# A change to a kernel

A Trainium2 kernel in raw Bass. Each change is traced through the code before it is run; then its result is given, and at the end why.

## The inputs

From the reference program:

~~~python
D_MODEL = 1024
BATCH = 1
SEQ = 1024
DEPTH = 1
DEC_BATCH = 8
DEC_SEQ = 4
PAST_LEN = 8192
PAGE_SIZE = 128
HEAD_DIM = 64
D_A = D_MODEL // 2
N_HEADS_A = D_A // HEAD_DIM
DILATED_PATTERNS = ((128, 1), (512, 4), (2048, 16))
MAX_WINDOW = max(w for w, _ in DILATED_PATTERNS)
BAND_BLOCK = 128
POOL_WINDOWS = (2, 4, 8, 16)
N_POOL_GROUPS = len(POOL_WINDOWS)
D_B = D_MODEL // 4
POOL_GROUP_DIM = D_B // N_POOL_GROUPS
POOL_BUF = max(POOL_WINDOWS) - 1
D_C = D_MODEL // 4
N_HEADS_C = D_C // HEAD_DIM
N_MEM = 256
D_MIX = D_A + D_B + D_C
D_IN = 3 * D_A + D_B + D_C
SPLITS = (D_A, 2 * D_A, 3 * D_A, 3 * D_A + D_B)
N_EXPERT_GROUPS = 4
EXPERTS_PER_GROUP = 8
TOP_K_INNER = 2
D_EXPERT = D_MODEL // 4
DN_ALPHA = (2.0 * DEPTH) ** 0.25
DN_BETA = (8.0 * DEPTH) ** -0.25
LN_EPS = 1e-5
ATTN_SCALE = HEAD_DIM ** -0.5
kernel_name = "hymba_dilated_pool_hmoe_step"
~~~

The reference program's inputs, by name, type and shape:

~~~text
x_prompt: float32 [1, 1024, 1024]
x_sample: float32 [8, 4, 1024]
cache_win_k: float32 [1, 8, 2048, 8, 64]
cache_win_v: float32 [1, 8, 2048, 8, 64]
state_pool: float32 [1, 8, 15, 256]
cache_mem_k: float32 [1, 8, 256, 4, 64]
cache_mem_v: float32 [1, 8, 256, 4, 64]
mem_prompt: float32 [1, 256, 1024]
w_in: float32 [1, 1024, 2048]
w_mem_kv: float32 [1, 1024, 512]
w_pool: float32 [1, 4, 64, 64]
pool_scale: float32 [1, 256]
w_o: float32 [1, 1024, 1024]
ln1_g: float32 [1, 1024]
ln1_b: float32 [1, 1024]
ln2_g: float32 [1, 1024]
ln2_b: float32 [1, 1024]
w_r1: float32 [1, 1024, 4]
b_r1: float32 [1, 4]
w_r2: float32 [1, 4, 1024, 8]
b_r2: float32 [1, 4, 8]
w_gate: float32 [1, 4, 8, 1024, 256]
w_up: float32 [1, 4, 8, 1024, 256]
w_down: float32 [1, 4, 8, 256, 1024]
~~~

## The kernel

This version passes the check below. Parts that the changes do not touch are left out, as marked.

~~~python
from contextlib import ExitStack
import concourse.bass as bass
# ... lines 3 to 8 stand in the diff
AX = mybir.AxisListType
P = 128
D = 1024
KT = D // P
SEQ = 1024
DB, DT = 8, 4
SMP = DB * DT
TOK = SEQ + SMP
CH = SEQ // P + 1
HD = 64
HA, HC = 8, 4
D_A, D_B, D_C = 512, 256, 256
N_MEM = 256
WB = 2048
PB = 15
PATTERNS = ((128, 1), (512, 4), (2048, 16))
NG, EPG = 4, 8
NE = NG * EPG
DE = 256
ALPHA = 2.0 ** 0.25
EPS = 1e-5
QS = -(HD ** -0.5)
MASKED = 1e30
FAR = [16 * j + t for j in range((WB - 512) // 16) for t in range(DT)]
NEAR = list(range(WB - 512, WB))
ROWS = FAR + NEAR
# ... lines 35 to 40 stand in the diff
BLOCKS = NPAIR // CAP
def distance_bias(dist):
# ... lines 43 to 77 left out
        self.eng, self.sem, self.n = eng, sem, 0
# ... lines 79 to 82 left out
def build(nc, I, O):
    ctx = ExitStack()
# ... lines 85 to 91 stand in the diff
        h1_d = nc.dram_tensor("h1_d", [TOK, D], F32, kind="Internal").ap()
# ... lines 93 to 99 stand in the diff
                v = v.rearrange("p (a b c) -> p a b c", a=dims[0], b=dims[1])
            elif len(dims) == 4:
                v = v.rearrange("p (a b c d) -> p a b c d", a=dims[0], b=dims[1], c=dims[2])
            return v
        def bank(n):
            return PS[:, 512 * n:512 * n + 512]
        ident, tri, ones, iota = (CS[:, P * n:P * n + P] for n in range(4))
        pool_inv = CS[:, 4 * P:4 * P + 34].rearrange("p (a b) -> p a b", a=2)
        tok1 = CS[:, 4 * P + 34:4 * P + 34 + CH]
        valid = CS[:, 4 * P + 34 + CH:4 * P + 34 + 2 * CH]
        QT, KTT, QC, UH = at(0, 4, TOK), at(4224, 4, TOK), at(8448, 2, TOK), 16
        V = at(10560, CH, D_A)
        KM, VM = at(15168, 2, N_MEM), at(15680, 2, D_C)
        UP = at(16192, 2, UH + SEQ)
        US = at(16192 + 2 * (UH + SEQ), 2, DB, PB + DT)
# ... lines 115 to 125 stand in the diff
        PTS = at(18576 + 6 * TOK, 2, 8, P)
# ... lines 127 to 130 left out
        SBIAS = at(49808, 960)
        DG = [at(50768 + 2 * P * s, 2, P) for s in range(2)]
        KN = at(51280, 512)
        INV = at(51792, P)
# ... lines 135 to 157 stand in the diff
        BN = ST[:, 300:300 + 24].rearrange("p (c s) -> p c s", c=2)
# ... lines 159 to 166 left out
        EB = at(35365, BLOCKS).bitcast(U32)
# ... lines 168 to 183 stand in the diff
        s_rd, s_dg, s_inv = sem("s_rd"), sem("s_dg"), sem("s_inv")
# ... lines 185 to 191 stand in the diff
        s_h1d = sem("s_h1d")
# ... lines 193 to 201 left out
        s_gb2, s_ah = sem("s_gb2"), sem("s_ah")
        s_yp = [sem(f"s_yp{i}") for i in range(3)]
        s_fp, s_zero = sem("s_fp"), sem("s_zero")
        s_f, s_f1, s_fz, s_fo, s_std2, s_nr2 = (sem(n) for n in ("s_f", "s_f1", "s_fz", "s_fo", "s_std2", "s_nr2"))
# ... lines 206 to 214 left out
            return eng.If(eng.value_load(FLAG[0:1, 0:1], min_val=0, max_val=1) > 0)
# ... lines 216 to 253 stand in the diff
        unit_items = []
        for u, (kind, hp, i) in enumerate(units):
# ... lines 256 to 258 left out
        NI = len(items)
        def item_done(eng, n):
            if n % 2 == 0:
                eng.wait_ge(s_Td, n // 2 + 1)
            else:
                eng.wait_ge(s_Ta, n // 2 + 1)
        extra = {u: [] for u in range(-1, NU)}
        extra[-1] = [("knew",)]
        sample_steps = ([("pool", j) for j in range(5)] + [("ss", s) for s in range(6)] + [("st", 0, 0), ("st", 0, 1)]
                        + [("ss", 6), ("ss", 7), ("pv", 0, 0), ("pv", 0, 1), ("st", 1, 0), ("st", 1, 1)]
# ... lines 269 to 277 stand in the diff
        x_before = [sum(len(extra[w]) for w in range(-1, u)) for u in range(NU)]
        ring_user = [e for e in xlist if e[0] in ("ss", "pv", "ms", "mpv")]
        ring_no = {e: n for n, e in enumerate(ring_user)}
# ... lines 281 to 289 left out
        def load_table(sp, hp):
# ... lines 291 to 297 stand in the diff
            off = RING[n % 2]
            if e[0] == "ss":
                return [at(off, 4, 4 * KC)], [I["winkT"][e[1]].rearrange("p a n -> p a n")]
            if e[0] == "pv":
                dst = at(off, 2, 4, 512)
                to, srcs = [], []
# ... lines 304 to 317 left out
        def load_gu(sp, e, j):
            for w, d in (("w_gate", WG), ("w_up", WU)):
                src = I[w][bass.ds(e, 1)].rearrange("o (k p) n -> p (o k) n", p=P)
                sp.dma_start(d[j], src).then_inc(s_g[j], 16)
        def load_dn(sp, e, j):
            src = I["w_down"][bass.ds(e, 1)].rearrange("o (k p) n -> p (o k) n", p=P)
            sp.dma_start(WD[j], src).then_inc(s_wd[j], 16)
        def load_expert(sp, e, j):
            load_gu(sp, e, j)
            load_dn(sp, e, j)
        R0 = 13600 + 324
        RM, RMP = at(R0, CH, NE), at(R0 + 288, CH, NE)
        RE = [at(R0 + 576, CH, NE), at(R0 + 864, CH, NE)]
# ... lines 331 to 337 stand in the diff
        def transposed_out(eng, copy, n):
# ... lines 339 to 347 left out
        GS = IDF[:, 2 * NE:3 * NE]
        @block.sync
        def _(sp):
# ... lines 351 to 386 stand in the diff
                    load_table(sp, 3)
# ... lines 388 to 392 left out
                if n == 1:
                    proj_done(sp, NPROJ - 1)
                    sp.dma_start(O["kT"].rearrange("(m p) n -> p m n", p=P), KTT[:, :, 0:SEQ]).then_inc(s_store, 16)
                    sp.dma_start(O["v"].rearrange("(c p) n -> p c n", p=P), V[:, 0:CH - 1, :]).then_inc(s_store, 16)
                    sp.dma_start(O["kmT"].rearrange("(m p) n -> p m n", p=P), KM).then_inc(s_store, 16)
                    sp.dma_start(O["vm"].rearrange("(m p) n -> p m n", p=P), VM).then_inc(s_store, 16)
                    sp.dma_start(O["uT"].rearrange("(m p) n -> p m n", p=P), UP[:, :, UH + SEQ - PB:UH + SEQ]).then_inc(s_store, 16)
                    sp.wait_ge(s_state, 48)
                    sp.dma_start(O["poolT_s"], USF[:, :, DT:DT + PB]).then_inc(s_store, 16)
                    for b in range(DB):
                        sp.dma_start(O["win_v_s"][b, WB - DT:WB, :], V[DT * b:DT * b + DT, CH - 1, :]).then_inc(s_store, 16)
                    sp.wait_ge(s_xe, xnum[("knew",)] + 1)
                    for b in range(DB):
# ... lines 406 to 413 stand in the diff
            sp.wait_ge(s_store, 16 * (6 + 2 * DB))
            for v, n in (("ln1_g", 0), ("ln1_b", 1)):
                sp.dma_start(GB[:, n, :], I[v].unsqueeze(0).broadcast_to([P, D])).then_inc(s_gb, 16)
            sp.dma_start(WRT, I["w_r"].rearrange("(k p) e -> p k e", p=P)).then_inc(s_gb, 16)
            sp.dma_start(RT[:, 0:36], I["b_r"].unsqueeze(0).broadcast_to([P, 36])).then_inc(s_gb, 16)
            def store_h1(c):
                sp.wait_ge(s_h1, c + 1)
                sp.dma_start(h1_d[c * P:c * P + rows(c), :], H1[0:rows(c), c, :]).then_inc(s_h1d, 16)
            for c in range(CH):
# ... lines 423 to 438 stand in the diff
                    sp.wait_ge(s_gu, i * 4 + (j - 3))
# ... lines 440 to 442 left out
            with overflow(sp):
                sp.wait_ge(s_y, NE)
                sp.wait_ge(o_eb, 1)
                with sp.Fori(0, BLOCKS) as b:
                    e = sp.value_load(EB[0:1, bass.ds(b, 1)], min_val=0, max_val=NE - 1)
                    sp.wait_ge(o_free, b + 1)
                    for w, d in (("w_gate", WG), ("w_up", WU), ("w_down", WD)):
                        sp.dma_start(d[0], I[w][bass.ds(e, 1)].rearrange("o (k p) n -> p (o k) n", p=P)).then_inc(o_w, 16)
                sp.wait_ge(o_s, 16 * BLOCKS)
# ... lines 452 to 458 stand in the diff
            def store_y(c):
                sp.wait_ge(s_fo, c + 1)
                sp.wait_ge(s_fp, c + 1)
                sp.dma_start(O["y"][c * P:c * P + rows(c), :], RF[c % 3][0:rows(c), :]).then_inc(s_out[c % 3], 16)
            for c in range(CH):
# ... lines 464 to 467 left out
                sp.dma_start(YP[c % 3][0:rows(c), :, :], pr[c * P:c * P + rows(c), :, :]).then_inc(s_yp[c % 3], 16)
# ... lines 469 to 474 left out
            for i in range(2):
                sp.wait_ge(s_copy[i], 16 * DB * 2)
        @block.tensor
# ... lines 478 to 499 stand in the diff
            def scores(u):
# ... lines 501 to 503 left out
                if kind == "c" and units[u - 2][0] == "c":
                    pe.wait_ge(s_exp, 2 * (u - 1))
# ... lines 506 to 516 left out
            def transposes(n):
                u, blocks, _ = items[n]
# ... lines 519 to 547 left out
            def x_step(e, u):
# ... lines 549 to 582 left out
                elif e[0] == "st":
                    _, g, hf = e
# ... lines 585 to 589 left out
                elif e[0] == "pv":
                    _, g, p = e
# ... lines 592 to 627 left out
            for u in range(NU):
# ... lines 629 to 633 left out
                        values(n - 1)
# ... lines 635 to 653 stand in the diff
                m = rows(c)
# ... lines 655 to 661 left out
            def router(c):
                m = rows(c)
                if c == 0:
                    pe.wait_ge(s_gb, 64)
# ... lines 666 to 732 left out
            with overflow(pe):
                pe.wait_ge(s_yd, NE)
                pe.wait_ge(s_ya, NE)
                with pe.Fori(0, BLOCKS) as b:
# ... lines 737 to 753 left out
                    for n in range(2):
                        for f in range(2):
                            last = mm(bank(4 + n), AT[0][:, f, :], WD[0][:, f, 512 * n:512 * n + 512], f == 0, f == 1)
                    last.then_inc(o_y, 1)
            with pe.Else():
# ... lines 759 to 771 stand in the diff
                    transposed_out(act, nc.scalar.copy, n).then_inc(s_Ta, 1)
            def exps(u, s):
# ... lines 774 to 780 left out
                src = sp[:, 0:w] if kind == "w" else PS[:, score_at(u, s):score_at(u, s) + w]
                nc.scalar.activation(sp[:, 0:w], src, ACT.Exp, scale=-1.0, bias=MN[:, x:x + 1],
                                     accum_out=DEN[:, x:x + 1]).then_inc(s_exp, 1)
# ... lines 784 to 800 left out
            for u in range(NU):
# ... lines 802 to 806 left out
                for j, n in enumerate(mine):
# ... lines 808 to 810 left out
                    for s in range(2):
                        if not small and j == min(2 * s, len(mine) - 1):
# ... lines 813 to 819 stand in the diff
                    act.wait_ge(s_ht, 2 * c + hf + 1)
                    if c >= 2:
                        act.wait_ge(s_rt, c - 1)
                    nc.scalar.copy(H1T[c % 2][:, 4 * hf:4 * hf + 4, 0:m],
                                   bank(4 + hf).rearrange("p (j n) -> p j n", j=4)[:, :, 0:m]).then_inc(s_hte, 1)
            for c in range(CH):
                m = rows(c)
# ... lines 827 to 836 stand in the diff
            act.wait_ge(s_rx, 1)
# ... lines 838 to 854 left out
            def y_half(i, j, first):
# ... lines 856 to 859 left out
                nc.scalar.activation(YS[j % 2][:, 0:512], PS[:, 2048 + 1024 * (j % 2):2048 + 1024 * (j % 2) + 512], ACT.Copy,
                                     scale=GS[:, bass.ds(e, 1)]).then_inc(s_ya, 1)
# ... lines 862 to 875 left out
            with overflow(act):
                with act.Fori(0, BLOCKS) as b:
# ... lines 878 to 883 left out
                    nc.scalar.activation(YS[0][:, 0:512], bank(4), ACT.Copy, scale=OLF[:, 2:3]).then_inc(o_ya, 1)
# ... lines 885 to 894 left out
        def _(dve):
            step = Steps(dve, s_dve)
# ... lines 897 to 910 stand in the diff
                    for hp in range(4):
                        for s in range(2):
                            r = slice(64 * s, 64 * s + 64)
                            last = V_.tensor_copy(QBD[r, g, hp, :, (2 * hp + s) * DT:(2 * hp + s) * DT + DT],
                                                  QT[r, hp, SEQ + 16 * g:SEQ + 16 * g + 16].rearrange("p (b t) -> p b t", t=DT))
                for hp in range(2):
                    for s in range(2):
                        for o in range(2):
                            r = slice(64 * s, 64 * s + 64)
                            c = o * 16 + (2 * hp + s) * DT
                            last = V_.tensor_copy(QBM[r, hp, :, c:c + DT].rearrange("p (b o) t -> p b o t", o=2)[:, :, o, :],
                                                  QC[r, hp, SEQ:TOK].rearrange("p (b o t) -> p b o t", o=2, t=DT)[:, :, o, :])
                last.then_inc(s_srd, 1)
# ... lines 924 to 942 left out
            def inverse(u):
                dve.wait_ge(s_exp, 2 * u + 2)
                V_.reciprocal(RD[:, 2 * u:2 * u + 2], DEN[:, 2 * u:2 * u + 2]).then_inc(s_rd, 1)
            def o_out(u):
# ... lines 947 to 951 left out
                V_.tensor_tensor(CAT[:, hp + (0 if kind == "w" else 6), i * P:i * P + P], b[:, 0:P], INV,
                                 ALU.mult).then_inc(s_OB, 1)
            def affine2(c):
                r = RF[c % 3][0:rows(c), 0:LN_SPLIT]
# ... lines 956 to 963 stand in the diff
                V_.tensor_scalar(p[:, 0:w], p[:, 0:w], SRD[:, g:g + 1], None, ALU.mult).then_inc(s_srd, 1)
            def x_out(e):
# ... lines 966 to 968 left out
                if e[0] == "knew":
                    V_.tensor_copy(KN[0:SMP, :], bx[0:SMP, :]).then_inc(s_xe, 1)
                elif e[0] == "pool":
                    if e[1] < 4:
                        t, hf = e[1] // 2, e[1] % 2
                        V_.tensor_scalar(CAT[:, 4 + t, 512 * hf:512 * hf + 512], bx, PSC[:, t:t + 1], None, ALU.mult).then_inc(s_xe, 1)
# ... lines 975 to 991 left out
                elif e[0] == "st":
                    _, g, hf = e
# ... lines 994 to 1033 left out
            for u in range(NU):
# ... lines 1035 to 1038 left out
                for j, n in enumerate(mine):
# ... lines 1040 to 1042 left out
                    for s in range(2):
                        if u + 2 < NU and j == min(2 * s, len(mine) - 1):
# ... lines 1045 to 1055 stand in the diff
                if c == 0:
                    dve.wait_ge(s_gb, 64)
                step(V_.tensor_tensor(h, h, GB[0:rows(c), 0, :], ALU.mult))
                V_.tensor_tensor(h, h, GB[0:rows(c), 1, :], ALU.add).then_inc(s_h1, 1)
            for c in range(CH):
                m = rows(c)
                dve.wait_ge(s_mix, c + 1)
# ... lines 1063 to 1069 left out
                step(last)
                V_.bn_aggr(MV[0:m, c, 0:2], BN[0:m, 0, :]).then_inc(s_r, 1)
# ... lines 1072 to 1080 stand in the diff
            step(V_.tensor_copy(LG[0:SMP, 8, :], bank(6)[0:SMP, 288:324]))
            dve.wait_ge(s_gb, 64)
# ... lines 1083 to 1248 left out
        @block.gpsimd
# ... lines 1250 to 1256 stand in the diff
            def sums(u, a, b, n, ap):
                step(G.tensor_tensor(ap(a, 0, 1, n), ap(u, 0, 1, n), ap(u, 0, 0, n - 1), ALU.add))
# ... lines 1259 to 1261 left out
            def prompt_ap(x, t0, lo, hi):
                return x[:, t0:2, lo:hi]
# ... lines 1264 to 1284 stand in the diff
                    pool.wait_ge(s_O, u - 1)
# ... lines 1286 to 1288 left out
            pool.wait_ge(s_mix, CH)
# ... lines 1290 to 1295 left out
            def await_(sem_, count):
# ... lines 1297 to 1327 left out
            with overflow(pool):
                with pool.Fori(0, BLOCKS) as b:
# ... lines 1330 to 1336 left out
                    pool.sem_inc(o_free, 1)
            with pool.Else():
                pool.nop()
            for c in range(CH):
                r = RF[c % 3][0:rows(c), LN_SPLIT:D]
# ... lines 1342 to 1349 stand in the diff
    a = {n: np.asarray(v) for n, v in i.items()}
    x = np.concatenate([a["x_prompt"].reshape(SEQ, D), a["x_sample"].reshape(SMP, D)])
# ... lines 1352 to 1385 left out
~~~

## The check

Each version is built for the chip and then run in the instruction-level simulator with its race detector on. The run must end, and the outputs must be finite and agree with the reference within bounds. A version can fail by a data race, a semaphore race, a deadlock, NaN or inf, wrong values, a read of memory that it has not written, or a refusal by the build. The simulator fills memory that was never written with NaN and refuses most reads of bytes that still belong to an earlier tile. The race detector takes semaphore waits and drains, with what follows from them, as order. Queue order serves between TensorE's matmuls and transposes, except in the row-tile case below; on another engine it does not order a compute instruction's write after an earlier compute instruction's read, whatever the distance. It also counts as data races, when nothing orders them, two engines on one PSUM bank and 32-partition quadrant, reads included; two matmuls from different row tiles of one tiling mode into one bank and quadrant; and two Pool instructions in which different Q7 cores both read or both write the same 16 partitions, the cores being counted from each operand's start partition. A wait on an engine's compute instruction covers its earlier compute instructions. Most reads of SBUF or PSUM bytes last written under another tensor's name are refused, padding included.

## Change 1, to the kernel above

~~~diff
--- before.py
+++ after.py
@@ -3,6 +3,7 @@
 import numpy as np
 from concourse import mybir
 F32 = mybir.dt.float32
+F32R = mybir.dt.float32r
 U32 = mybir.dt.uint32
 ALU = mybir.AluOpType
 ACT = mybir.ActivationFunctionType
@@ -35,6 +36,8 @@
 NK = len(ROWS)
 KC = NK // 4
 NVT = NK // P
+ARENA = 51984
+COPIES_FIRST = 24
 CAP = 128
 LN_SPLIT = 320
 NPAIR = 2 * TOK
@@ -85,7 +88,19 @@
     with ctx:
         def sem(name):
             return ctx.enter_context(nc.semaphore(name))
-        AR = ctx.enter_context(nc.sbuf_tensor("arena", [P, 51920], F32))
+        def overlay(name, off, a, b):
+            with ExitStack() as place:
+                if off:
+                    place.enter_context(nc.sbuf_tensor(name + "_before", [P, off], F32))
+                t = place.enter_context(nc.sbuf_tensor(name, [P, a * b], F32R))
+            return t[:, :].rearrange("p (a b) -> p a b", a=a)
+        XH, XL = overlay("x_high", 27024, KT, TOK), overlay("x_low", 18576, KT, TOK)
+        WH = [overlay(f"w_high{sl}", 39568 + 8192 * sl, KT, 512) for sl in range(2)]
+        WL = [overlay(f"w_low{sl}", 35472 + 8192 * sl, KT, 512) for sl in range(2)]
+        WOH, WOL = overlay("wo_high", 0, KT, D), overlay("wo_low", 27024, KT, D)
+        CATH, CATL = overlay("cat_high", 8448, KT, TOK), overlay("cat_low", 18576, KT, TOK)
+        arenas = [(lo, hi, ctx.enter_context(nc.sbuf_tensor(name, [P, hi - lo], F32))) for name, lo, hi in
+                  (("front", 0, 18576), ("middle", 18576, 27024), ("back", 27024, ARENA))]
         PS = ctx.enter_context(nc.psum_tensor("psum", [P, 8 * 512], F32))
         CS = ctx.enter_context(nc.sbuf_tensor("consts", [P, 4 * P + 34 + 2 * CH], F32))
         ST = ctx.enter_context(nc.sbuf_tensor("stats", [P, 420], F32))
@@ -93,7 +108,7 @@
         pair_d = nc.dram_tensor("pair_d", [NPAIR, D], F32, kind="Internal").ap()
         def at(off, *dims):
             n = int(np.prod(dims))
-            v = AR[:, off:off + n]
+            v, = (t[:, off - lo:off - lo + n] for lo, hi, t in arenas if lo <= off and off + n <= hi)
             if len(dims) == 2:
                 v = v.rearrange("p (a b) -> p a b", a=dims[0])
             elif len(dims) == 3:
@@ -115,11 +130,9 @@
         USF = at(16192 + 2 * (UH + SEQ), 2 * DB, PB + DT)
         SS = at(16192, 2, 960)
         CAT = at(18576, KT, TOK)
-        PA = AR[:, 18576 + 6 * TOK:18576 + 6 * TOK + 2 * (UH + SEQ)].rearrange("p (a b) -> p a b", a=2)
-        PBUF = AR[:, 18576 + 2 * TOK:18576 + 2 * TOK + 2 * (UH + SEQ)].rearrange("p (a b) -> p a b", a=2)
-        XT = at(27024, KT, TOK)
-        WR = [at(35472 + 4096 * s, KT, 512) for s in range(3)]
-        MT = at(47760, KT, N_MEM)
+        PA, PBUF = at(18576 + 6 * TOK, 2, UH + SEQ), at(18576 + 2 * TOK, 2, UH + SEQ)
+        XF, WF = at(18576, KT, TOK), [at(35472 + 8192 * s, KT, 512) for s in range(2)]
+        MT = at(39568, KT, N_MEM)
         RING = [27024, 27024 + 4096]
         SP = [at(x, 1024) for x in (35472, 36496, 37520, 38544, 41616, 42640)]
         PTB = [at(39568 + 512 * s, 4, P) for s in range(4)]
@@ -135,23 +148,24 @@
         OA = at(51280, 512)
         SA, SBF = at(27024 + 3584, 2, DB, PB + DT), at(31120 + 3584, 2, DB, PB + DT)
         WO = at(27024, KT, D)
-        XR = [at(35472 + D * s, D) for s in range(2)]
-        GB = at(37520, 2, D)
-        H1 = at(0, CH, D)
-        H1T = [at(9216 + D * s, KT, P) for s in range(2)]
-        RB = [at(11264 + D * s, D) for s in range(2)]
-        WRT = at(13312, KT, 36)
+        H1 = at(35472, CH, D)
+        GB = at(44688, 2, D)
+        XR = [at(46736 + D * s, D) for s in range(2)]
+        RB = [at(48784 + D * s, D) for s in range(2)]
+        H1T = [at(50832, KT, P), at(16896, KT, P)]
+        WRT = at(17920, KT, 36)
         LG = at(13600, CH, 36)
-        SLOT = [39568, 45712, 18576, 24720]
-        WG = [at(s, KT, DE) for s in SLOT]
-        WU = [at(s + 2048, KT, DE) for s in SLOT]
-        WD = [at(s + 4096, 2, D) for s in SLOT]
+        SLOT = [(0, 2048, 4096), (18576, 20624, 22672), (24720, 27024, 6144), (45712, 47760, 49808)]
+        WG = [at(g, KT, DE) for g, _, _ in SLOT]
+        WU = [at(u, KT, DE) for _, u, _ in SLOT]
+        WD = [at(d, 2, D) for _, _, d in SLOT]
         XG = [at(30864 + D * s, D) for s in range(2)]
         XGT = [at(32912 + D * s, KT, P) for s in range(2)]
         SIL = [at(13312 + 2048 + 256 * s, 2, P) for s in range(2)]
         AT = [at(13312 + 2560 + 256 * s, 2, P) for s in range(2)]
         YS = [at(9216 + D * s, D) for s in range(2)]
-        YP = [at(39568 + 2048 * s, 2, D) for s in range(3)]
+        GB2 = at(11264, 2, D)
+        YP = [at(off, 2, D) for off in (24720, 27024, 29072)]
         RF = [at(18576 + D * s, D) for s in range(3)]
         MN, DEN, RD = ST[:, 0:96], ST[:, 96:192], ST[:, 192:288]
         SMN, SDEN, SRD = ST[:, 288:291], ST[:, 291:294], ST[:, 294:297]
@@ -168,16 +182,16 @@
         OPOS, OVAL = at(15872 + 512, 2, CH), at(15872 + 530, 2, CH, 4)
         OLF, OLI = at(16500, 4), at(16504, 2).bitcast(U32)
         OPRE = [at(16510, NE), at(16542, NE)]
-        OTMP = at(39568 + 6144, BLOCKS, NE)
+        OTMP = at(SLOT[1][0], BLOCKS, NE)
         s_const, s_bias = sem("s_const"), sem("s_bias")
         s_xk = [sem(f"s_xk{k}") for k in range(KT)]
         s_w = [sem(f"s_w{g}") for g in range(5)]
         s_mem, s_state = sem("s_mem"), sem("s_state")
-        s_proj = sem("s_proj")
+        s_proj, s_hi, s_lo = sem("s_proj"), sem("s_hi"), sem("s_lo")
         s_pe_d, s_pe_a = sem("s_pe_d"), sem("s_pe_a")
         s_copy = [sem(f"s_copy{i}") for i in range(2)]
         s_store = sem("s_store")
-        s_halo, s_pool = sem("s_halo"), sem("s_pool")
+        s_sum, s_pool = sem("s_sum"), sem("s_pool")
         s_tb = [sem(f"s_tb{i}") for i in range(2)]
         s_ring = [sem(f"s_ring{i}") for i in range(2)]
         s_S, s_min, s_exp = sem("s_S"), sem("s_min"), sem("s_exp")
@@ -185,7 +199,8 @@
         s_T, s_Td, s_Ta, s_PV, s_O, s_OB = sem("s_T"), sem("s_Td"), sem("s_Ta"), sem("s_PV"), sem("s_O"), sem("s_OB")
         s_xp, s_xe, s_sexp, s_smin, s_srd = sem("s_xp"), sem("s_xe"), sem("s_sexp"), sem("s_smin"), sem("s_srd")
         s_dve, s_pl, s_ac = sem("s_dve"), sem("s_pl"), sem("s_ac")
-        s_wo, s_gb, s_mix, s_r = sem("s_wo"), sem("s_gb"), sem("s_mix"), sem("s_r")
+        s_wo = [sem(f"s_wo{i}") for i in range(2)]
+        s_gb, s_mix, s_r = sem("s_gb"), sem("s_mix"), sem("s_r")
         s_x = [sem(f"s_x{i}") for i in range(2)]
         s_std, s_nrm, s_z, s_h1 = sem("s_std"), sem("s_nrm"), sem("s_z"), sem("s_h1")
         s_ht, s_hte, s_rt = sem("s_ht"), sem("s_hte"), sem("s_rt")
@@ -216,38 +231,72 @@
         def rows(c):
             return P if c < CH - 1 else SMP
         W_G = {"q": 0, "k": 1, "v": 2, "u": 3, "m": 4}
-        W_SLOT = [0, 1, 2, 0, 1]
+        W_SLOT = [0, 1, 0, 1, 0]
         proj = []
-        def proj_tile(dest3, wgrp, col):
-            w = WR[W_SLOT[W_G[wgrp]]]
-            return [(d, lambda k, c=col, w=w: w[:, k, c:c + P], lambda k, a=a, n=n: XT[:, k, a:a + n], W_G[wgrp], s, P, n)
+        def parts(high, low, *ix):
+            return tuple(t[(slice(None),) + ix] for t in (high, low))
+        def proj_tile(dest3, grp, col):
+            sl = W_SLOT[W_G[grp]]
+            return [(d, lambda k, c=col, sl=sl: parts(WH[sl], WL[sl], k, slice(c, c + P)),
+                     lambda k, a=a, n=n: parts(XH, XL, k, slice(a, a + n)), W_G[grp], s, P, n)
                     for d, a, n, s in dest3]
-        for m in range(4):
-            proj += proj_tile([(QT[:, m, 0:512], 0, 512, QS), (QT[:, m, 512:1024], 512, 512, QS)], "q", m * P)
-        for m in range(4):
-            proj += proj_tile([(QT[:, m, SEQ:TOK], SEQ, SMP, QS)], "q", m * P)
-        for m in range(4):
-            proj += proj_tile([(KTT[:, m, a:a + n], a, n, 1.0) for a, n in ((0, 512), (512, 512), (SEQ, SMP))], "k", m * P)
+        W3 = TOK // 3
+        for dest, grp, scale in ((QT, "q", QS), (KTT, "k", 1.0)):
+            for m in range(4):
+                proj += proj_tile([(dest[:, m, a:a + W3], a, W3, scale) for a in range(0, TOK, W3)], grp, m * P)
         for c in range(CH):
-            proj.append((V[0:rows(c), c, :], lambda k, c=c: XT[:, k, c * P:c * P + rows(c)],
-                         lambda k: WR[2][:, k, :], W_G["v"], 1.0, rows(c), 512))
+            proj.append((V[0:rows(c), c, :], lambda k, c=c: parts(XH, XL, k, slice(c * P, c * P + rows(c))),
+                         lambda k: parts(WH[0], WL[0], k, slice(0, 512)), W_G["v"], 1.0, rows(c), 512))
         for m in range(2):
-            proj += proj_tile([(UP[:, m, UH:UH + 512], 0, 512, 1.0), (UP[:, m, UH + 512:UH + SEQ], 512, 512, 1.0),
-                               (US[:, m, :, PB:PB + DT], SEQ, SMP, 1.0)], "u", m * P)
-        n_u = len(proj)
+            proj += proj_tile([(QC[:, m, a:a + W3], a, W3, QS) for a in range(0, TOK, W3)], "u", D_B + m * P)
         for m in range(2):
-            proj += proj_tile([(QC[:, m, a:a + n], a, n, QS) for a, n in ((0, 512), (512, 512), (SEQ, SMP))], "u", D_B + m * P)
+            proj += proj_tile([(UP[:, m, UH:UH + W3], 0, W3, 1.0), (UP[:, m, UH + W3:UH + 2 * W3], W3, W3, 1.0),
+                               ((UP[:, m, UH + 2 * W3:UH + SEQ], US[:, m, :, PB:PB + DT]), 2 * W3, W3, 1.0)], "u", m * P)
         n_x = len(proj)
         for m in range(2):
-            proj.append((KM[:, m, :], lambda k, m=m: WR[1][:, k, m * P:m * P + P], lambda k: MT[:, k, :], W_G["m"], 1.0, P, N_MEM))
+            proj.append((KM[:, m, :], lambda k, m=m: WF[0][:, k, m * P:m * P + P], lambda k: MT[:, k, :], W_G["m"], 1.0, P, N_MEM))
         for m in range(2):
-            proj.append((VM[:, m, :], lambda k, m=m: MT[:, k, m * P:m * P + P], lambda k: WR[1][:, k, 256:512], W_G["m"], 1.0, P, N_MEM))
+            proj.append((VM[:, m, :], lambda k, m=m: MT[:, k, m * P:m * P + P], lambda k: WF[0][:, k, 256:512], W_G["m"], 1.0, P, N_MEM))
         NPROJ = len(proj)
         last_of = {g: max(n for n, t in enumerate(proj) if t[3] == g) for g in range(5)}
+        def proj_out(n, copy):
+            d, _, _, _, _, m, w = proj[n]
+            src = bank(n % 8)[0:m, 0:w]
+            if isinstance(d, tuple):
+                copy(d[0], src[:, 0:w - SMP])
+                return copy(d[1], src[:, w - SMP:w].rearrange("p (b t) -> p b t", t=DT))
+            return copy(d, src)
         def proj_done(eng, n):
             eng.wait_ge(s_pe_d, n // 2 + 1)
             if n >= 1:
                 eng.wait_ge(s_pe_a, (n + 1) // 2)
+        splits = []
+        for k in range(KT):
+            splits += [(s_xk[k], 32, XF[:, k, :], XH[:, k, :], XL[:, k, :]),
+                       (s_xk[k], 32, WF[0][:, k, :], WH[0][:, k, :], WL[0][:, k, :])]
+        for g in (1, 2, 3):
+            sl = W_SLOT[g]
+            splits += [(s_w[g], 16) + tuple(t[sl][:, k:k + 2, :] for t in (WF, WH, WL)) for k in range(0, KT, 2)]
+        splits_of = {0: range(0, 2 * KT), 1: range(2 * KT, 2 * KT + 4), 2: range(2 * KT + 4, 2 * KT + 8), 3: range(2 * KT + 8, 2 * KT + 12)}
+        def rounded_part(act, j):
+            load, count, full, high, _ = splits[j]
+            act.wait_ge(load, count)
+            nc.scalar.copy(high, full).then_inc(s_hi, 1)
+        def rest(dve, j):
+            _, _, full, high, low = splits[j]
+            dve.wait_ge(s_hi, j + 1)
+            nc.vector.tensor_tensor(low, full, high.bitcast(F32), ALU.subtract).then_inc(s_lo, 1)
+        def splits_after(n):
+            for g in (2, 3):
+                q = n // 2 - (last_of[g - 2] // 2 + 1)
+                if 0 <= q < 4:
+                    return [splits_of[g][q]]
+            return []
+        def wo_parts(k):
+            return WO[:, k, :], WOH[:, k, :], WOL[:, k, :]
+        def cat_parts(c):
+            return tuple(t[:, :, c * P:c * P + rows(c)] for t in (CAT, CATH, CATL))
+        WO_SPLIT_AT = {44: (0, 1), 45: (2, 3), 46: (4, 5), 47: (6, 7)}
         units = [("w", hp, i) for hp in range(4) for i in range(8)] + [("c", hp, i) for hp in range(2) for i in range(8)]
         NU = len(units)
         items = []
@@ -269,9 +318,9 @@
                         + [("pv", 0, 2), ("pv", 0, 3), ("ot", 0)] + [("pv", 1, p) for p in range(4)] + [("ot", 1)])
         for j, e in enumerate(sample_steps):
             extra[32 - len(sample_steps) + j].append(e)
-        extra[34].append(("ms",))
-        extra[36].append(("mt",))
-        extra[38].append(("mpv",))
+        extra[32].append(("ms",))
+        extra[34].append(("mt",))
+        extra[36].append(("mpv",))
         xlist = [e for u in range(-1, NU) for e in extra[u]]
         xnum = {e: n for n, e in enumerate(xlist)}
         xbank = {e: 6 + (u + 1) % 2 for u in range(-1, NU) for e in extra[u]}
@@ -291,7 +340,7 @@
             if hp >= 2:
                 sp.wait_ge(s_min, 2 * 8 * (hp - 1))
             elif hp == 0:
-                proj_done(sp, last_of[2])
+                proj_done(sp, n_x - 1)
             for s in range(2):
                 sp.dma_start(TB[hp % 2][s], I["c_table"][2 * hp + s]).then_inc(s_tb[hp % 2], 16)
         def ring_load(n, e):
@@ -331,7 +380,7 @@
         RL = at(R0 + 1152, CH, NE)
         RANK = at(17800, CH, NE)
         RX = at(R0 + 1440, CH, NE)
-        RV = AR[:, 9216:9216 + 2 * CH * 96].rearrange("p (k c n) -> p k c n", k=2, c=CH)
+        RV = at(9216, 2, CH, 96)
         OH = [at(32912 + P * s, P) for s in range(4)]
         IDX = at(34960, 3 * NE).bitcast(U32)
         IDF = at(35056, 3 * NE)
@@ -351,36 +400,33 @@
             xv = I["xT"].rearrange("(k p) n -> p k n", p=P)
             wv = I["w_in"].rearrange("(k p) n -> p k n", p=P)
             for k in range(KT):
-                sp.dma_start(XT[:, k, :], xv[:, k, :]).then_inc(s_xk[k], 16)
-                sp.dma_start(WR[0][:, k, :], wv[:, k, 0:512]).then_inc(s_xk[k], 16)
+                sp.dma_start(XF[:, k, :], xv[:, k, :]).then_inc(s_xk[k], 16)
+                sp.dma_start(WF[0][:, k, :], wv[:, k, 0:512]).then_inc(s_xk[k], 16)
                 if k == 1:
                     sp.dma_start(CS[:, :], I["c_small"]).then_inc(s_const, 16)
-            sp.dma_start(WR[1], wv[:, :, 512:1024]).then_inc(s_w[1], 16)
-            sp.dma_start(WR[2], wv[:, :, 1024:1536]).then_inc(s_w[2], 16)
-            sp.dma_start(MT, I["memT"].rearrange("(k p) n -> p k n", p=P)).then_inc(s_mem, 16)
-            sp.dma_start(SBIAS, I["c_sample"]).then_inc(s_bias, 16)
+            sp.dma_start(WF[1], wv[:, :, 512:1024]).then_inc(s_w[1], 16)
             sp.dma_start(USF[:, :, 0:PB], I["stateT"]).then_inc(s_state, 16)
             sp.dma_start(WPL2[:, :, :], I["w_pool"].rearrange("(m h) c e -> (h c) m e", h=2)).then_inc(s_state, 16)
             sp.dma_start(PSC, I["pool_scale"]).then_inc(s_state, 16)
             copies = [(t, b, r) for t in "kv" for b in range(DB) for r in range(2)]
             half = (WB - DT) // 2
-            for n, (t, b, r) in enumerate(copies):
-                if n == 5:
-                    proj_done(sp, last_of[0])
-                    sp.dma_start(WR[0], wv[:, :, 1536:2048]).then_inc(s_w[3], 16)
-                if n == 14:
-                    proj_done(sp, last_of[1])
-                    sp.dma_start(WR[1], I["w_mem_kv"].rearrange("(k p) n -> p k n", p=P)).then_inc(s_w[4], 16)
+            def copy_cache(n):
+                t, b, r = copies[n]
                 if n >= 2:
                     sp.wait_ge(s_copy[n % 2], 16 * (n // 2))
                 sp.dma_start(O["win_" + t + "_s"][b, r * half:(r + 1) * half, :],
                              I["cache_win_" + t][b, DT + r * half:DT + (r + 1) * half, :]).then_inc(s_copy[n % 2], 16)
-                if n == 26:
-                    load_table(sp, 0)
-            load_table(sp, 1)
+            for n in range(COPIES_FIRST):
+                copy_cache(n)
+            load_table(sp, 0)
+            sp.dma_start(SBIAS, I["c_sample"]).then_inc(s_bias, 16)
             for n, e in enumerate(ring_user):
                 if n == 0:
                     proj_done(sp, n_x - 1)
+                if n >= 1 and COPIES_FIRST + n - 1 < len(copies):
+                    copy_cache(COPIES_FIRST + n - 1)
+                if n == 1:
+                    load_table(sp, 1)
                 if n == 2:
                     load_table(sp, 2)
                 if n == 7:
@@ -406,8 +452,8 @@
                         sp.dma_start(O["win_k_s"][b, WB - DT:WB, :], KN[DT * b:DT * b + DT, :]).then_inc(s_store, 16)
             sp.wait_ge(s_xp, len(xlist))
             wo = I["w_o"].rearrange("(k p) n -> p k n", p=P)
-            sp.dma_start(WO[:, :, 0:512], wo[:, :, 0:512]).then_inc(s_wo, 16)
-            sp.dma_start(WO[:, :, 512:1024], wo[:, :, 512:1024]).then_inc(s_wo, 16)
+            sp.dma_start(WO[:, 0:4, :], wo[:, 0:4, :]).then_inc(s_wo[0], 16)
+            sp.dma_start(WO[:, 4:8, :], wo[:, 4:8, :]).then_inc(s_wo[1], 16)
             item_done(sp, NI - 1)
             item_done(sp, NI - 2)
             sp.wait_ge(s_OB, NU)
@@ -423,16 +469,15 @@
                 if c >= 2:
                     sp.wait_ge(s_r, c - 1)
                 sp.dma_start(XR[c % 2][0:rows(c), :], I["x"][c * P:c * P + rows(c), :]).then_inc(s_x[c % 2], 16)
-                if c == 3:
-                    load_expert(sp, 0, 0)
-                if c == 5:
-                    load_expert(sp, 1, 1)
                 if c >= 3:
                     store_h1(c - 3)
+            sp.wait_ge(s_mix, CH)
+            load_expert(sp, 0, 0)
             for c in range(CH - 3, CH):
                 store_h1(c)
-            sp.wait_ge(s_mix, CH)
+            load_expert(sp, 1, 1)
             load_expert(sp, 2, 2)
+            sp.wait_ge(s_rt, CH)
             load_expert(sp, 3, 3)
             with sp.Fori(1, NE // 4) as i:
                 for j in range(4):
@@ -452,7 +497,7 @@
             with sp.Else():
                 sp.nop()
             for v, n in (("ln2_g", 0), ("ln2_b", 1)):
-                sp.dma_start(GB[:, n, :], I[v].unsqueeze(0).broadcast_to([P, D])).then_inc(s_gb2, 16)
+                sp.dma_start(GB2[:, n, :], I[v].unsqueeze(0).broadcast_to([P, D])).then_inc(s_gb2, 16)
             sp.wait_ge(s_ys[0], 16 * (NE // 2))
             sp.wait_ge(s_ys[1], 16 * (NE // 2))
             pr = pair_d.rearrange("(k n) d -> n k d", k=2)
@@ -478,22 +523,30 @@
         def _(pe):
             def mm(out, lhsT, rhs, start, stop):
                 return nc.tensor.matmul(out, lhsT, rhs, start=start, stop=stop, skip_group_check=True)
+            def product(n, k):
+                _, lt, rh, g, _, m, w = proj[n]
+                out, l, r = bank(n % 8)[0:m, 0:w], lt(k), rh(k)
+                if g == 4:
+                    return mm(out, l, r, k == 0, k == KT - 1)
+                mm(out, l[0], r[0], k == 0, False)
+                mm(out, l[0], r[1], False, False)
+                return mm(out, l[1], r[0], False, k == KT - 1)
             for k in range(KT):
-                pe.wait_ge(s_xk[k], 32)
+                pe.wait_ge(s_lo, 2 * k + 2)
                 for n in range(8):
-                    _, lt, rh, _, _, m, w = proj[n]
-                    last = mm(bank(n)[0:m, 0:w], lt(k), rh(k), k == 0, k == KT - 1)
+                    last = product(n, k)
                     if k == KT - 1:
                         last.then_inc(s_proj, 1)
             for n in range(8, NPROJ):
-                _, lt, rh, g, _, m, w = proj[n]
-                if g:
-                    pe.wait_ge(s_w[g], 16)
+                g = proj[n][3]
+                if 1 <= g < 4:
+                    pe.wait_ge(s_lo, splits_of[g][-1] + 1)
                 if g == 4:
+                    pe.wait_ge(s_w[4], 16)
                     pe.wait_ge(s_mem, 16)
                 proj_done(pe, n - 8)
                 for k in range(KT):
-                    last = mm(bank(n % 8)[0:m, 0:w], lt(k), rh(k), k == 0, k == KT - 1)
+                    last = product(n, k)
                 last.then_inc(s_proj, 1)
             proj_done(pe, NPROJ - 1)
             pe.wait_ge(s_const, 16)
@@ -635,19 +688,20 @@
                 for e in extra[u]:
                     x_step(e, u)
             values(NI - 1)
-            item_done(pe, NI - 1)
-            item_done(pe, NI - 2)
-            pe.wait_ge(s_xe, len(xlist))
-            pe.wait_ge(s_wo, 32)
-            pe.wait_ge(s_exp, 2 * NU)
+            pe.wait_ge(s_OB, NU)
             def mix(c):
                 if c >= 2:
                     pe.wait_ge(s_r, c - 1)
                 m = rows(c)
+                pe.wait_ge(s_lo, len(splits) + KT + c + 1)
                 for n in range(2):
+                    o = PS[0:m, 1024 * (c % 2) + 512 * n:1024 * (c % 2) + 512 * n + 512]
                     for k in range(KT):
-                        last = mm(PS[0:m, 1024 * (c % 2) + 512 * n:1024 * (c % 2) + 512 * n + 512],
-                                  CAT[:, k, c * P:c * P + m], WO[:, k, 512 * n:512 * n + 512], k == 0, k == KT - 1)
+                        cat_h, cat_l = (t[:, k, :] for t in cat_parts(c)[1:])
+                        wo_h, wo_l = (t[:, 512 * n:512 * n + 512] for t in wo_parts(k)[1:])
+                        mm(o, cat_h, wo_h, k == 0, False)
+                        mm(o, cat_h, wo_l, False, False)
+                        last = mm(o, cat_l, wo_h, False, k == KT - 1)
                 last.then_inc(s_mix, 1)
             def h1_transposes(c):
                 pe.wait_ge(s_h1, c + 1)
@@ -759,13 +813,13 @@
                 pe.nop()
         @block.scalar
         def _(act):
+            for j in range(splits_of[1][-1] + 1):
+                rounded_part(act, j)
             for n in range(1, NPROJ, 2):
-                d, _, _, _, scale, m, w = proj[n]
                 act.wait_ge(s_proj, n + 1)
-                src = bank(n % 8)[0:m, 0:w]
-                if len(d.shape) == 3:
-                    src = src.rearrange("p (b t) -> p b t", t=DT)
-                nc.scalar.activation(d, src, ACT.Copy, scale=scale).then_inc(s_pe_a, 1)
+                proj_out(n, lambda to, src: nc.scalar.activation(to, src, ACT.Copy, scale=proj[n][4])).then_inc(s_pe_a, 1)
+                for j in splits_after(n):
+                    rounded_part(act, j)
             def evac(n):
                 if n % 2:
                     act.wait_ge(s_T, n + 1)
@@ -813,7 +867,20 @@
                             exps(u + 1, s)
                 for e in extra[u]:
                     x_act(e)
+                for k in WO_SPLIT_AT.get(u, ()):
+                    act.wait_ge(s_wo[k // 4], 16)
+                    act.wait_ge(s_S, 2 * 32)
+                    act.wait_ge(s_store, 16 * (6 + 2 * DB))
+                    full, high, _ = wo_parts(k)
+                    nc.scalar.copy(high, full).then_inc(s_hi, 1)
             spread(NU - 1)
+            def cat_rounded(c):
+                act.wait_ge(s_OB, NU)
+                act.wait_ge(s_xe, len(xlist))
+                full, high, _ = cat_parts(c)
+                nc.scalar.copy(high, full).then_inc(s_hi, 1)
+            cat_rounded(0)
+            cat_rounded(1)
             def h1t_copy(c):
                 m = rows(c)
                 for hf in range(2):
@@ -827,10 +894,10 @@
                 act.wait_ge(s_r, c + 1)
                 nc.scalar.activation(MV[0:m, c, 2:3], MV[0:m, c, 1:2], ACT.Sqrt, bias=EPSC[0:m, :]).then_inc(s_std, 1)
                 act.wait_ge(s_nrm, c + 1)
-                if c == 0:
-                    act.wait_ge(s_store, 16 * (6 + 2 * DB))
                 nc.scalar.activation(H1[0:m, c, :], RB[c % 2][0:m, :], ACT.Identity, scale=MV[0:m, c, 2:3],
                                      bias=MV[0:m, c, 3:4]).then_inc(s_z, 1)
+                if c + 2 < CH:
+                    cat_rounded(c + 2)
                 if c >= 1:
                     h1t_copy(c - 1)
             h1t_copy(CH - 1)
@@ -897,14 +964,33 @@
             V_ = nc.vector
             step(V_.memset(EPSC, EPS))
             step(V_.memset(UP[:, :, 0:UH], 0.0))
+            for j in range(splits_of[1][-1] + 1):
+                rest(dve, j)
             for n in range(0, NPROJ, 2):
-                d, _, _, _, scale, m, w = proj[n]
                 dve.wait_ge(s_proj, n + 1)
-                src = bank(n % 8)[0:m, 0:w]
-                if len(d.shape) == 3:
-                    src = src.rearrange("p (b t) -> p b t", t=DT)
-                V_.tensor_scalar(d, src, scale, None, ALU.mult).then_inc(s_pe_d, 1)
+                proj_out(n, lambda to, src: V_.tensor_scalar(to, src, proj[n][4], None, ALU.mult)).then_inc(s_pe_d, 1)
+                for j in splits_after(n):
+                    rest(dve, j)
             proj_done(dve, NPROJ - 1)
+            def pool_differences():
+                dve.wait_ge(s_sum, 1)
+                for t in range(2):
+                    for g in range(2):
+                        r = slice(64 * g, 64 * g + 64)
+                        src = (PA, PBUF)[g]
+                        step(V_.tensor_tensor(PA[r, t, UH:UH + 16], src[r, t, UH:UH + 16], pool_inv[r, t, 0:16], ALU.mult))
+                        step(V_.tensor_tensor(PA[r, t, UH:UH + 16], PA[r, t, UH:UH + 16], UP[r, t, UH:UH + 16], ALU.subtract))
+                        last = V_.scalar_tensor_tensor(PA[r, t, UH + 16:UH + SEQ], src[r, t, UH + 16:UH + SEQ], pool_inv[r, t, 16:17],
+                                                       UP[r, t, UH + 16:UH + SEQ], ALU.mult, ALU.subtract)
+                last.then_inc(s_pool, 1)
+                dve.wait_ge(s_sum, 2)
+                for t in range(2):
+                    for g in range(2):
+                        r = slice(64 * g, 64 * g + 64)
+                        src = (SA, SBF)[g]
+                        last = V_.scalar_tensor_tensor(SA[r, t, :, PB:PB + DT], src[r, t, :, PB:PB + DT], pool_inv[r, t, 16:17],
+                                                       US[r, t, :, PB:PB + DT], ALU.mult, ALU.subtract)
+                last.then_inc(s_pool, 1)
             def sample_queries():
                 step(V_.memset(at(47760, 1536), 0.0))
                 for g in range(2):
@@ -956,8 +1042,8 @@
                 dve.wait_ge(s_fz, c + 1)
                 if c == 0:
                     dve.wait_ge(s_gb2, 32)
-                step(V_.tensor_tensor(r, r, GB[0:rows(c), 0, 0:LN_SPLIT], ALU.mult))
-                V_.tensor_tensor(r, r, GB[0:rows(c), 1, 0:LN_SPLIT], ALU.add).then_inc(s_fo, 1)
+                step(V_.tensor_tensor(r, r, GB2[0:rows(c), 0, 0:LN_SPLIT], ALU.mult))
+                V_.tensor_tensor(r, r, GB2[0:rows(c), 1, 0:LN_SPLIT], ALU.add).then_inc(s_fo, 1)
             def normalise(g, w, p):
                 dve.wait_ge(s_sexp, g + 1)
                 step(V_.reciprocal(SRD[:, g:g + 1], SDEN[:, g:g + 1]))
@@ -1045,11 +1131,23 @@
                             mins(u + 2, s)
                         if u and j == s == 0:
                             o_out(u - 1)
+                if u == 2:
+                    sample_queries()
                 if u == 3:
-                    sample_queries()
+                    pool_differences()
                 for e in extra[u]:
                     x_out(e)
+                for k in WO_SPLIT_AT.get(u, ()):
+                    full, high, low = wo_parts(k)
+                    dve.wait_ge(s_hi, len(splits) + k + 1)
+                    V_.tensor_tensor(low, full, high.bitcast(F32), ALU.subtract).then_inc(s_lo, 1)
             o_out(NU - 1)
+            def cat_rest(c):
+                full, high, low = cat_parts(c)
+                dve.wait_ge(s_hi, len(splits) + KT + c + 1)
+                V_.tensor_tensor(low, full, high.bitcast(F32), ALU.subtract).then_inc(s_lo, 1)
+            cat_rest(0)
+            cat_rest(1)
             def affine(c):
                 h = H1[0:rows(c), c, :]
                 dve.wait_ge(s_z, c + 1)
@@ -1072,9 +1170,9 @@
                 dve.wait_ge(s_std, c + 1)
                 step(V_.reciprocal(MV[0:m, c, 2:3], MV[0:m, c, 2:3]))
                 V_.scalar_tensor_tensor(MV[0:m, c, 3:4], MV[0:m, c, 0:1], -1.0, MV[0:m, c, 2:3], ALU.mult, ALU.mult).then_inc(s_nrm, 1)
-                if c:
-                    affine(c - 1)
-            affine(CH - 1)
+                affine(c)
+                if c + 2 < CH:
+                    cat_rest(c + 2)
             step(V_.memset(LG, 0.0))
             dve.wait_ge(s_rt, CH)
             step(V_.tensor_copy(LG[:, 0:8, :].rearrange("p c e -> p (c e)"), bank(6)[:, 0:288]))
@@ -1250,7 +1348,15 @@
         def _(pool):
             step = Steps(pool, s_pl)
             G = nc.gpsimd
-            proj_done(pool, n_u - 1)
+            wv = I["w_in"].rearrange("(k p) n -> p k n", p=P)
+            proj_done(pool, last_of[0])
+            G.dma_start(WF[0], wv[:, :, 1024:1536]).then_inc(s_w[2], 16)
+            proj_done(pool, last_of[1])
+            G.dma_start(WF[1], wv[:, :, 1536:2048]).then_inc(s_w[3], 16)
+            proj_done(pool, last_of[2])
+            G.dma_start(WF[0], I["w_mem_kv"].rearrange("(k p) n -> p k n", p=P)).then_inc(s_w[4], 16)
+            G.dma_start(MT, I["memT"].rearrange("(k p) n -> p k n", p=P)).then_inc(s_mem, 16)
+            proj_done(pool, n_x - 1)
             pool.wait_ge(s_state, 48)
             pool.wait_ge(s_dve, 2)
             pool.wait_ge(s_const, 16)
@@ -1264,21 +1370,9 @@
             def sample_ap(x, t0, lo, hi):
                 return x[:, t0, :, lo:hi] if t0 else x[:, :, :, lo:hi]
             sums(UP, PA, PBUF, UH + SEQ, prompt_ap)
-            for t in range(2):
-                for g in range(2):
-                    r = slice(64 * g, 64 * g + 64)
-                    src = (PA, PBUF)[g]
-                    step(G.tensor_tensor(PA[r, t, UH:UH + 16], src[r, t, UH:UH + 16], pool_inv[r, t, 0:16], ALU.mult))
-                    step(G.tensor_scalar(PA[r, t, UH + 16:UH + SEQ], src[r, t, UH + 16:UH + SEQ], pool_inv[r, t, 16:17], None, ALU.mult))
-            G.tensor_tensor(PA[:, :, UH:UH + SEQ], PA[:, :, UH:UH + SEQ], UP[:, :, UH:UH + SEQ], ALU.subtract).then_inc(s_pool, 1)
-            proj_done(pool, n_x - 1)
+            pool.sem_inc(s_sum, 1)
             sums(US, SA, SBF, PB + DT, sample_ap)
-            for t in range(2):
-                for g in range(2):
-                    r = slice(64 * g, 64 * g + 64)
-                    src = (SA, SBF)[g]
-                    step(G.tensor_scalar(SA[r, t, :, PB:PB + DT], src[r, t, :, PB:PB + DT], pool_inv[r, t, 16:17], None, ALU.mult))
-            G.tensor_tensor(SA[:, :, :, PB:PB + DT], SA[:, :, :, PB:PB + DT], US[:, :, :, PB:PB + DT], ALU.subtract).then_inc(s_pool, 1)
+            pool.sem_inc(s_sum, 1)
             for u in range(NU):
                 pool.wait_ge(s_rd, u + 1)
                 if u >= 2:
@@ -1342,8 +1436,8 @@
                 pool.wait_ge(s_fz, c + 1)
                 if c == 0:
                     pool.wait_ge(s_gb2, 32)
-                step(G.tensor_tensor(r, r, GB[0:rows(c), 0, LN_SPLIT:D], ALU.mult))
-                G.tensor_tensor(r, r, GB[0:rows(c), 1, LN_SPLIT:D], ALU.add).then_inc(s_fp, 1)
+                step(G.tensor_tensor(r, r, GB2[0:rows(c), 0, LN_SPLIT:D], ALU.mult))
+                G.tensor_tensor(r, r, GB2[0:rows(c), 1, LN_SPLIT:D], ALU.add).then_inc(s_fp, 1)
 _OUT = {"y": (TOK, D), "kT": (D_A, SEQ), "v": (SEQ, D_A), "uT": (D_B, PB), "kmT": (D_C, N_MEM), "vm": (N_MEM, D_C),
         "win_k_s": (DB, WB, D_A), "win_v_s": (DB, WB, D_A), "poolT_s": (P, 2 * DB, PB)}
 def laid_out(i):
~~~

### Trace

1. Hunks, offsets in fp32 elements.
- `F32R`, `ARENA = 51984`, `COPIES_FIRST = 24` are added.
- `overlay` adds float32r tensors: `XH` 27024, `XL` 18576, `WL` 35472/43664, `WH` 39568/47760, `WOH` 0, `WOL` 27024, `CATH` 8448, `CATL` 18576. The arena becomes `front`, `middle`, `back`.
- `at` picks an arena. `XF`, `WF`, `MT`, `H1`, `GB`, `XR`, `RB`, `H1T`, `WRT`, `SLOT`, `GB2`, `YP`, `OTMP` get new offsets.
- New semaphores: `s_hi`, `s_lo`, `s_sum`, two `s_wo`.
- `proj` is re-tiled to 352 columns; `splits` and helpers are added.
- `ms`, `mt`, `mpv` move to units 32, 34, 36.
- SP: loads, cache copies, tables, `WO` halves and expert loads are reordered.
- PE: three matmuls per product; five waits before `mix` are replaced.
- ScalarE and VectorE gain the splits; `pool_differences` moves to VectorE; `affine(c)` comes earlier.
- Pool issues four loads and two `sem_inc(s_sum)`.

2. Space. 51984·4 = 207936, `CS` 564·4 = 2256, `ST` 1680: 211872 bytes against about 212992. Growth is 256 bytes; any other tensors are in lines left out. Views near an arena edge: `USF` ends at 18576, `PA` at 26992, `XF` at 27024, `WG[2]` at 26768, `WH[1]` and `WD[3]` at 51856. None straddles.

3. Numbering. q is 0–11, k 12–23, v 24–32, `QC` 33–38, u 39–44, so `n_x` = 45 and `NPROJ` = 49. `last_of` is 11, 23, 32, 44, 48. Tuple destinations are n = 41 and 44: 352 − 32 = 320 columns, and `UH + 704 : UH + 1024` is 320 wide. 352 fp32 fits a bank; `start` is on the first of 24 matmuls only.

4. Split counts. `splits` has 28 entries. Both engines run j = 0..19 first. `splits_after` gives j = 20..23 at n = 12..19 and j = 24..27 at n = 24..31, once per engine. PE waits `s_lo` 2k+2, then 20, 24, 28, which match. Is there a cycle? VectorE after n = 12 waits `s_hi` 21. ScalarE gives it after n = 13 and `s_w[2]`. PE's n = 13 needs only `s_lo` 20 and `proj_done(5)`, and Pool's load needs `proj_done(11)`. All precede it.

5. Slot reuse. Pool overwrites `WL[0]` bytes after `proj_done(11)`: `s_pe_d` 6 (n = 10) and `s_pe_a` 6 (n = 11). For 23 the counts are 12 and 12. For 32 they are 17 and 16, before `WF[0]` and `MT` (over `WH[0]`). `WH` is rewritten only after `s_w[g]`, which follows those waits. `rest` writes `low` over `full` after `s_hi` j+1.

6. Names. PE reads `x_high`, `w_high*` after `rounded_part` wrote them, and `x_low`, `w_low*` after `rest` did. Group 4 reads `WF[0]` and `MT`, freshly loaded under `back`, behind `s_w[4]` and `s_mem`. `SBIAS` at 49808 loads after `proj_done(44)` in `load_table(sp, 0)`, counts 23 and 22. `TB`'s offset is left out. Does `sums` read a column of `PA`, `SA` or `SBF` still owned by `x_low` or `x_high`? The printed step writes columns 1..n from `u`; the later steps are left out.

7. Pooling. Pool waits `proj_done(44)` before writing `PA` and `PBUF` over `XL`. VectorE waits `s_sum` 1 and 2 at u = 3. `sem_inc` runs on the sequencer, and the Trainium skill, "PSUM — Partial Sum Buffer", warns that such an increment does not signal completion. It is sound only if the last add of `sums` went through `step`; the printed add does, the rest and `Steps` are left out. Inside `pool_differences` the unstepped ops touch disjoint (r, t) blocks, and all operands start at partition `r`. The 27 sample steps begin at unit 5, after u = 3.

8. Copies and extras. `ring_user` has 18 entries, so copies 24..31 go out at n = 1..8. Each `s_copy` gets 16 DMAs, matching `16 * DB * 2`. `xbank` for 32, 34, 36 is 7, unchanged from 34, 36, 38.

9. `WO` split. `WOH` (0..8192) covers `QT` and most of `KTT`. ScalarE waits `s_S` 64 for the 32 window units, `s_store` 352 for the `kT` store, and `s_wo`, whose loads follow `s_xp` = `len(xlist)`, reached at unit 36. That also covers `sample_queries`, provided PE's sample steps wait on `s_srd` in the lines left out. `s_hi` runs 29..36, equal to `len(splits) + k + 1`.

10. `CAT` split. `CATH` (8448..16896) covers `QC`, `V`, `KM`, `VM` and part of `UP`/`SS`. `cat_rounded` waits `s_OB` NU and `s_xe`; the stores were awaited in step 9. Chunk c gives `s_hi` and `s_lo` 37 + c, which `mix(c)` awaits: 37 for c = 0, 41 for c = 4, 45 for c = 8. Do the removed PE waits expose banks 0–3? `cat_rest(0)` follows every attention-phase VectorE instruction and waits on `cat_rounded(0)`, which follows every ScalarE one, and a wait covers earlier instructions. Closed by `pe.wait_ge(s_lo, ...)`. The removed `s_store` wait guarded `H1` at 0, where it no longer lives.

11. LayerNorm loop. ScalarE issues `cat_rounded(c + 2)` before `h1t_copy(c - 1)`, so `mix(c + 2)` may precede the transposes of c − 1 without a cycle. The PE loop itself is left out. `affine(c)` waits `s_z` c+1, produced after `s_nrm` c+1, and this also frees `RB`. `H1T[0]` overlaps `INV` (51792), whose reads end at `s_OB` NU. `memset(LG)` at 13600 lands on `CATH` after VectorE's `s_mix` 9. `RT`'s offset is left out.

12. Experts. Slots 0, 1, 2 cover `WOH`, `CATL`, `WOL` bytes and load after `s_mix` CH. Slot 3 (45712..51856) covers half of `GB`, and `XR`, `RB`, `H1T[0]`, and loads after `s_rt` CH, downstream of `s_h1`. `H1` ends at 44688, clear of it. `RANK` (17800) overlaps `WRT`; VectorE waits `s_rt` CH before the routing lines, which are left out. `GB2` (11264..13312) lies between `YS` and `LG`. `YP[2]` reaches 31120 over `XG[0]` and loads after both `s_ys` waits. The writers of `XG`, now over `wo_low` bytes, are left out.

13. Legality. The DMAs move float32 to float32, so no cast arises. The Trainium skill, "PSUM — Partial Sum Buffer", notes float32r matmuls with fewer than 128 output partitions, as at c = 8. On ScalarE or VectorE writing float32r the Trainium skill does not say. The dropped low·low term is second order.

14. Weighing. No printed line gives a certain fault. Possible ones, in order met: a refusal over float32r or the overlays, a stale-name read in unprinted lines, and the `s_sum` increment. The riskiest new access is `cat_rounded` writing over `V` and `VM`, closed by `act.wait_ge(s_OB, NU)` with the `s_store` wait. The version is expected to pass.

Verdict before the run: it passes the check (chance of passing: 64 in 100).

### Result

The version passed the check.

## Why change 1 passed

A near version read memory that it had not written, or went out of bounds:

~~~text
RuntimeError: Attempt to read data for sbuf tensor cat_full (id: 30) accessed memory that's potentially conflicting with
  - arena (line 105, 
~~~

From that version to this one (the hunks that bear on the fault; 7 others are left out):

~~~diff
--- before.py
+++ after.py
@@ -89,19 +89,17 @@
         def sem(name):
             return ctx.enter_context(nc.semaphore(name))
-        def overlay(name, off, a, b, dtype=F32R):
+        def overlay(name, off, a, b):
             with ExitStack() as place:
                 if off:
                     place.enter_context(nc.sbuf_tensor(name + "_before", [P, off], F32))
-                t = place.enter_context(nc.sbuf_tensor(name, [P, a * b], dtype))
+                t = place.enter_context(nc.sbuf_tensor(name, [P, a * b], F32R))
             return t[:, :].rearrange("p (a b) -> p a b", a=a)
-        XF, XH, XL = (overlay("x_" + n, off, KT, TOK, t) for n, off, t in
-                      (("full", 18576, F32), ("high", 27024, F32R), ("low", 18576, F32R)))
-        WF, WH, WL = ([overlay(f"w_{n}{sl}", off + 8192 * sl, KT, 512, t) for sl in range(2)] for n, off, t in
-                      (("full", 35472, F32), ("high", 39568, F32R), ("low", 35472, F32R)))
-        WO, WOH, WOL = (overlay("wo_" + n, off, KT, D, t) for n, off, t in
-                        (("full", 27024, F32), ("high", 0, F32R), ("low", 27024, F32R)))
-        CATF, CATH, CATL = (overlay("cat_" + n, off, KT, TOK, t) for n, off, t in
-                           (("full", 18576, F32), ("high", 8448, F32R), ("low", 18576, F32R)))
-        AR = ctx.enter_context(nc.sbuf_tensor("arena", [P, ARENA], F32))
+        XH, XL = overlay("x_high", 27024, KT, TOK), overlay("x_low", 18576, KT, TOK)
+        WH = [overlay(f"w_high{sl}", 39568 + 8192 * sl, KT, 512) for sl in range(2)]
+        WL = [overlay(f"w_low{sl}", 35472 + 8192 * sl, KT, 512) for sl in range(2)]
+        WOH, WOL = overlay("wo_high", 0, KT, D), overlay("wo_low", 27024, KT, D)
+        CATH, CATL = overlay("cat_high", 8448, KT, TOK), overlay("cat_low", 18576, KT, TOK)
+        arenas = [(lo, hi, ctx.enter_context(nc.sbuf_tensor(name, [P, hi - lo], F32))) for name, lo, hi in
+                  (("front", 0, 18576), ("middle", 18576, 27024), ("back", 27024, ARENA))]
         PS = ctx.enter_context(nc.psum_tensor("psum", [P, 8 * 512], F32))
         CS = ctx.enter_context(nc.sbuf_tensor("consts", [P, 4 * P + 34 + 2 * CH], F32))
@@ -184,5 +183,5 @@
         OLF, OLI = at(16500, 4), at(16504, 2).bitcast(U32)
         OPRE = [at(16510, NE), at(16542, NE)]
-        OTMP = at(SLOT[1], BLOCKS, NE)
+        OTMP = at(SLOT[1][0], BLOCKS, NE)
         s_const, s_bias = sem("s_const"), sem("s_bias")
         s_xk = [sem(f"s_xk{k}") for k in range(KT)]
~~~

The place most easily broken is the read of `CAT` in `cat_rounded` and `cat_rest`. The check refuses most reads of bytes last written under another tensor's name; the near version's message shows this rule at work. `o_out` and `x_out` write through `CAT = at(18576, KT, TOK)`, a view of the arena tensor. The near version read the same bytes through `CATF`, a separate float32 overlay named `cat_full` at 18576, and the message names that pair: `cat_full` read against `arena`. The reading instruction is not named; it is likely `nc.scalar.copy(high, full)` in `cat_rounded(0)`, since `cat_rest(0)` waits for it on `s_hi`.

The line that keeps it right is `for t in (CAT, CATH, CATL)` in `cat_parts`. `CAT` spans 18576 to 27024 (8 × 1056 = 8448 elements), exactly `middle`, so writer and reader share one name. `CATH` and `CATL` are then written under their own names before `mix(c)` passes `s_lo` at 37 + c. In the kernel before the change, `mix` read `CAT` directly.

The printed hunks change no wait, and `cat_full` lay at the same offset as `CAT`, 18576, so they show a fault of naming, not of order. They remove the `cat_full` overlay altogether; the near version's `cat_parts` line and its waits are not printed. No run on a chip is shown.

The trace in hindsight. The forecast was right. Steps 6 and 10 carried it, but step 6 checked names for the projection operands and the printed step of `sums`, not for `CAT`, and step 10 closed the `CAT` split by waits without stating that `cat_parts` reads `CAT` under the name `o_out` writes, which is where the near version failed. The run settles, for the simulator, the three doubts of step 14: float32r and the overlays build, no stale-name read occurs, and `pool.sem_inc(s_sum, 1)` raises no race. Steps 2, 6, 7, 9, 11 and 12 rested on left-out lines.

To carry over. When a change lays separately named SBUF tensors over an arena, find for each read the name under which those bytes were last written: for this check, the full-precision source of a high/low split must be read under the tensor name its producers wrote, through any view of that tensor, not through a new overlay at the same offset that they did not write.
